# A change to a kernel

A Trainium2 kernel in Tile. Each change is traced through the code before it is run; then its result is given, and at the end why.

## The reference

~~~python
import math
import jax, jax.numpy as jnp
from jax import lax
import numpy as np
D_MODEL = 1024
BATCH = 1
SEQ = 1024
DEPTH = 2
CHUNK = 64
N_A = DEPTH // 2
N_B = DEPTH - N_A
GMLP_BLOCK = 128
GATE_DIM = 2 * D_MODEL
A_GROUPS = 8
A_GROUP_DIM = GATE_DIM // A_GROUPS
B_HEADS = 8
QK_NOPE = 128
QK_ROPE = 64
V_HEAD = 128
Q_LORA = 384
KV_LORA = 256
ROPE_THETA = 10000.0
Q_BLOCK = 128
D_FF = 4 * D_MODEL
EPS = 1e-6
kernel_name = "yoco_gmlp_mla_sqrelu_trunk"
def rmsnorm(x, g):
    xf = x.astype(jnp.float32)
    y = xf * lax.rsqrt(jnp.mean(xf * xf, axis=-1, keepdims=True) + EPS)
    return (y * g.astype(jnp.float32)).astype(x.dtype)
def layernorm(x, g, b):
    xf = x.astype(jnp.float32)
    mu = jnp.mean(xf, axis=-1, keepdims=True)
    var = jnp.mean(jnp.square(xf - mu), axis=-1, keepdims=True)
    y = (xf - mu) * lax.rsqrt(var + EPS)
    return (y * g.astype(jnp.float32) + b.astype(jnp.float32)).astype(x.dtype)
def rope_angles(positions):
    inv_freq = ROPE_THETA ** (-jnp.arange(0, QK_ROPE, 2, dtype=jnp.float32) / QK_ROPE)
    return positions.astype(jnp.float32)[..., None] * inv_freq
def apply_rope(x, ang):
    xf = x.astype(jnp.float32)
    x1, x2 = jnp.split(xf, 2, axis=-1)
    c, s = jnp.cos(ang), jnp.sin(ang)
    return jnp.concatenate([x1 * c - x2 * s, x2 * c + x1 * s], axis=-1).astype(x.dtype)
def chunk_mask(q_idx, k_idx):
    return (k_idx[None, :] // CHUNK) <= (q_idx[:, None] // CHUNK)
def gmlp_mixer(hn, w_in, ln_g, ln_b, w_s, b_s, w_out):
    B, S, _ = hn.shape
    z = jax.nn.gelu(hn @ w_in, approximate=False)
    u, v = jnp.split(z, 2, axis=-1)
    v = layernorm(v, ln_g, ln_b)
    nb = S // GMLP_BLOCK
    vb = v.reshape(B, nb, GMLP_BLOCK, A_GROUPS, A_GROUP_DIM)
    idx = jnp.arange(GMLP_BLOCK)
    ws = jnp.where(chunk_mask(idx, idx)[None], w_s, jnp.zeros_like(w_s))
    sv = jnp.einsum('gij,bnjgc->bnigc', ws, vb) + b_s.T[None, None, :, :, None]
    return (u * sv.reshape(B, S, GATE_DIM)) @ w_out
def shared_latent_kv(h, positions, src_g, w_kv_a, kv_a_g, w_kv_b):
    B, S, _ = h.shape
    hn = rmsnorm(h, src_g)
    ckv = hn @ w_kv_a
    c_kv, k_pe = ckv[..., :KV_LORA], ckv[..., KV_LORA:]
    c_kv = rmsnorm(c_kv, kv_a_g)
    kv = (c_kv @ w_kv_b).reshape(B, S, B_HEADS, QK_NOPE + V_HEAD)
    k_nope, v = kv[..., :QK_NOPE], kv[..., QK_NOPE:]
    k_pe = apply_rope(k_pe, rope_angles(positions))
    return k_nope, k_pe, v
def chunk_causal_mla_attention(q_nope, q_pe, k_nope, k_pe, v):
    B, S, H, _ = q_nope.shape
    nb = S // Q_BLOCK
    qn = q_nope.reshape(B, nb, Q_BLOCK, H, QK_NOPE).transpose(1, 0, 2, 3, 4)
    qp = q_pe.reshape(B, nb, Q_BLOCK, H, QK_ROPE).transpose(1, 0, 2, 3, 4)
    k_idx = jnp.arange(S)
    scale = (QK_NOPE + QK_ROPE) ** -0.5
    def one_block(args):
        qn_b, qp_b, i = args
        s = (jnp.einsum('bqhd,bkhd->bhqk', qn_b, k_nope).astype(jnp.float32)
             + jnp.einsum('bqhd,bkd->bhqk', qp_b, k_pe).astype(jnp.float32)) * scale
        q_idx = i * Q_BLOCK + jnp.arange(Q_BLOCK)
        s = jnp.where(chunk_mask(q_idx, k_idx)[None, None], s, jnp.finfo(jnp.float32).min)
        p = jax.nn.softmax(s, axis=-1).astype(v.dtype)
        return jnp.einsum('bhqk,bkhd->bqhd', p, v)
    out = lax.map(one_block, (qn, qp, jnp.arange(nb)))
    return out.transpose(1, 0, 2, 3, 4).reshape(B, S, H, V_HEAD)
def mla_mixer(hn, kv, positions, w_q_a, q_g, w_q_b, w_o):
    B, S, _ = hn.shape
    k_nope, k_pe, v = kv
    cq = rmsnorm(hn @ w_q_a, q_g)
    q = (cq @ w_q_b).reshape(B, S, B_HEADS, QK_NOPE + QK_ROPE)
    q_nope = q[..., :QK_NOPE]
    q_pe = apply_rope(q[..., QK_NOPE:], rope_angles(positions)[:, :, None, :])
    o = chunk_causal_mla_attention(q_nope, q_pe, k_nope, k_pe, v)
    return o.reshape(B, S, B_HEADS * V_HEAD) @ w_o
def sq_relu_mlp(hn, w1, w2):
    return jnp.square(jax.nn.relu(hn @ w1)) @ w2
def setup_inputs(seed: int = 0) -> dict:
    key = jax.random.key(seed)
    ks = jax.random.split(key, 24)
    def nrm(k, shape, fan_in, mult=1.0):
        return jax.random.normal(k, shape, jnp.float32) * (mult * fan_in ** -0.5)
    def gain(k, shape):
        return 1.0 + 0.05 * jax.random.normal(k, shape, jnp.float32)
    x = jax.random.normal(ks[0], (BATCH, SEQ, D_MODEL), jnp.float32)
    offset = jax.random.randint(ks[1], (BATCH, 1), 0, 4096, dtype=jnp.int32)
    positions = offset + jnp.arange(SEQ, dtype=jnp.int32)[None, :]
    return {
        "x": x,
        "positions": positions,
        "norm_mix_g": gain(ks[2], (DEPTH, D_MODEL)),
        "norm_mlp_g": gain(ks[3], (DEPTH, D_MODEL)),
        "a_w_in": nrm(ks[4], (N_A, D_MODEL, 2 * GATE_DIM), D_MODEL),
        "a_ln_v_g": gain(ks[5], (N_A, GATE_DIM)),
        "a_ln_v_b": 0.02 * jax.random.normal(ks[6], (N_A, GATE_DIM), jnp.float32),
        "a_w_s": nrm(ks[7], (N_A, A_GROUPS, GMLP_BLOCK, GMLP_BLOCK), GMLP_BLOCK, 0.5),
        "a_b_s": 1.0 + 0.1 * jax.random.normal(ks[8], (N_A, A_GROUPS, GMLP_BLOCK), jnp.float32),
        "a_w_out": nrm(ks[9], (N_A, GATE_DIM, D_MODEL), GATE_DIM),
        "b_w_q_a": nrm(ks[10], (N_B, D_MODEL, Q_LORA), D_MODEL),
        "b_q_norm_g": gain(ks[11], (N_B, Q_LORA)),
        "b_w_q_b": nrm(ks[12], (N_B, Q_LORA, B_HEADS * (QK_NOPE + QK_ROPE)), Q_LORA),
        "b_w_o": nrm(ks[13], (N_B, B_HEADS * V_HEAD, D_MODEL), B_HEADS * V_HEAD),
        "kv_src_norm_g": gain(ks[14], (D_MODEL,)),
        "kv_w_a": nrm(ks[15], (D_MODEL, KV_LORA + QK_ROPE), D_MODEL),
        "kv_a_norm_g": gain(ks[16], (KV_LORA,)),
        "kv_w_b": nrm(ks[17], (KV_LORA, B_HEADS * (QK_NOPE + V_HEAD)), KV_LORA),
        "mlp_w1": nrm(ks[18], (DEPTH, D_MODEL, D_FF), D_MODEL),
        "mlp_w2": nrm(ks[19], (DEPTH, D_FF, D_MODEL), D_FF, 0.5),
        "final_norm_g": gain(ks[20], (D_MODEL,)),
    }
def reference(x, positions, norm_mix_g, norm_mlp_g, a_w_in, a_ln_v_g, a_ln_v_b, a_w_s,
              a_b_s, a_w_out, b_w_q_a, b_q_norm_g, b_w_q_b, b_w_o, kv_src_norm_g, kv_w_a,
              kv_a_norm_g, kv_w_b, mlp_w1, mlp_w2, final_norm_g):
    h = x
    kv = None
    for l in range(DEPTH):
        hn = rmsnorm(h, norm_mix_g[l])
        if l < N_A:
            h = h + gmlp_mixer(hn, a_w_in[l], a_ln_v_g[l], a_ln_v_b[l], a_w_s[l],
                               a_b_s[l], a_w_out[l])
        else:
            j = l - N_A
            h = h + mla_mixer(hn, kv, positions, b_w_q_a[j], b_q_norm_g[j], b_w_q_b[j], b_w_o[j])
        h = h + sq_relu_mlp(rmsnorm(h, norm_mlp_g[l]), mlp_w1[l], mlp_w2[l])
        if l == N_A - 1:
            kv = shared_latent_kv(h, positions, kv_src_norm_g, kv_w_a, kv_a_norm_g, kv_w_b)
    return rmsnorm(h, final_norm_g)
_drawn_inputs = setup_inputs
def setup_inputs(seed=0):
    import zlib
    import numpy as np
    out = dict(_drawn_inputs(seed))
    spreads = {}
    factors = {'a_ln_v_g': 4.544,
     'a_ln_v_b': 8.0,
     'b_q_norm_g': 8.0,
     'kv_src_norm_g': 5.178,
     'kv_a_norm_g': 5.189}
    for name, (base, spread) in spreads.items():
        noise = np.random.default_rng([zlib.crc32(name.encode()), seed]).standard_normal(out[name].shape)
        drawn = base * np.exp(spread * noise) if base else spread * noise
        out[name] = __import__('jax').numpy.asarray(drawn.astype(out[name].dtype))
    for name, factor in factors.items():
        out[name] = (out[name] * factor).astype(out[name].dtype)
    return out
~~~

## The kernel

This version passes the check below. Parts that the changes do not touch are left out, as marked.

~~~python
import math
from contextlib import ExitStack
import concourse.bass as bass
import concourse.tile as tile
from concourse import mybir
from concourse.masks import make_identity
from concourse._compat import with_exitstack
F32 = mybir.dt.float32
F32R = mybir.dt.float32r
I32 = mybir.dt.int32
BF16 = mybir.dt.bfloat16
AF = mybir.ActivationFunctionType
# ... lines 13 to 15 left out
DRAM = bass.MemoryType.DRAM
P = 128
S = 1024
D = 1024
NT = S // P
# ... lines 21 to 30 left out
DFF = 4 * D
EPS = 1e-6
THETA = 10000.0
CHUNK = 64
NEG = -3.0e38
N_SLOT = 31
N_W = 6
N_WR = 4
N_ST = 4
N_T2 = 7
def _inv_2pi_pieces(n):
    import numpy as np
    from fractions import Fraction
    pi = Fraction(314159265358979323846264338327950288419716939937510, 10 ** 50)
    rest = 1 / (2 * pi)
    out = []
    for _ in range(n):
# ... lines 48 to 50 left out
        out.append(float(v))
# ... lines 52 to 54 left out
def trunk_kernel(ctx: ExitStack, tc: tile.TileContext, ins, out):
# ... lines 56 to 58 left out
    wp = ctx.enter_context(tc.tile_pool(name="wp", bufs=N_W))
    wrp = ctx.enter_context(tc.tile_pool(name="wrp", bufs=N_WR))
    stp = ctx.enter_context(tc.tile_pool(name="stp", bufs=N_ST))
    t2p = ctx.enter_context(tc.tile_pool(name="t2p", bufs=N_T2))
    dpool = ctx.enter_context(tc.tile_pool(name="dpool", bufs=1, space=DRAM))
    psp = ctx.enter_context(tc.tile_pool(name="psp", bufs=8, space=PSUM))
    uid = [0]
    def nm(s):
        uid[0] += 1
        return f"{s}{uid[0]}"
    def slot(shape, dt, name):
        return act.tile(shape, dt, tag="s", name=nm(name))
    def wslot(shape, dt, name):
        return wp.tile(shape, dt, tag="w", name=nm(name))
    def t2(shape, name, dt=F32):
        return t2p.tile(shape, dt, tag="t2", name=nm(name))
    def ps(name):
        return psp.tile([P, 512], F32, tag="ps", name=nm(name))
    def flat(ap):
        return ap.rearrange("p a b -> p (a b)")
# ... lines 79 to 87 left out
    rows = [
# ... lines 89 to 92 left out
        ("qn", ins["b_q_norm_g"][0], 3), ("kvn", ins["kv_a_norm_g"], 2),
    ]
    nrow = sum(n for _, _, n in rows)
# ... lines 96 to 101 left out
    def load_gains(part):
        grow = t2([nrow, P], "grow")
        n0 = n1 = gcol[part[0][0]]
        for name, ap, n in part:
            nc.scalar.dma_start(grow[n1 - n0:n1 - n0 + n, :], ap.rearrange("(r p) -> r p", p=P))
            n1 += n
        gps = ps("gps")
        nc.tensor.transpose(gps[:, :n1 - n0], grow[:n1 - n0], ident[:n1 - n0, :n1 - n0])
# ... lines 110 to 116 stand in the diff
    load_gains(rows[:1])
    def gain(name, k):
        c = gcol[name] + k
        return gT[:, c:c + 1]
    def rsqrt(dst, src, mult, n):
        xx = cpool.tile([P, 8], F32, tag="rs_x", bufs=2, name=nm("rsx"))[:, :n]
        ii = cpool.tile([P, 8], I32, tag="rs_i", bufs=2, name=nm("rsi"))[:, :n]
        aa = cpool.tile([P, 8], F32, tag="rs_a", bufs=2, name=nm("rsa"))[:, :n]
        yy = cpool.tile([P, 8], F32, tag="rs_y", bufs=2, name=nm("rsy"))[:, :n]
        nc.vector.tensor_scalar(xx, src, mult, EPS, op0=ALU.mult, op1=ALU.add)
        nc.vector.tensor_scalar(ii, xx.bitcast(I32), 1, None, op0=ALU.logical_shift_right)
        nc.vector.tensor_scalar(yy.bitcast(I32), ii, -1.0, float(0x5F3759DF), op0=ALU.mult, op1=ALU.add)
        for it in range(3):
            nc.vector.scalar_tensor_tensor(aa, yy, -0.5, xx, op0=ALU.mult, op1=ALU.mult)
            nc.vector.tensor_tensor(aa, aa, yy, op=ALU.mult)
            nc.vector.scalar_tensor_tensor(dst if it == 2 else yy, aa, 1.5, yy, op0=ALU.add, op1=ALU.mult)
# ... lines 133 to 138 left out
    def bcast_rows(dst, col, j):
        pp = ps("bcp")
        for t in range(4):
            dg = cpool.tile([P, P], F32, tag="dg", bufs=2, name=nm("dg"))
            nc.scalar.mul(dg, ident, col[:, 4 * j + t:4 * j + t + 1])
            nc.tensor.matmul(pp[:, t * P:(t + 1) * P], lhsT=ones, rhs=dg, start=True, stop=True)
        nc.scalar.copy(dst[:, j * 512:(j + 1) * 512], pp)
    def split(hi, lo, src, eng=nc.vector):
        nc.scalar.copy(hi, src)
        eng.tensor_tensor(lo, src, hi.bitcast(F32), op=ALU.subtract)
    def split_gain(hi, lo, src, g):
        nc.scalar.mul(hi, src, g)
        nc.vector.scalar_tensor_tensor(lo, src, g, hi.bitcast(F32), op0=ALU.mult, op1=ALU.subtract)
# ... lines 152 to 165 stand in the diff
        return w
    newest = [None]
# ... lines 168 to 174 stand in the diff
    def load_rows(src, k_par, csl, pool=None):
        shape = [P, 4, csl.stop - csl.start]
        r = slot(shape, F32, "wr") if pool == "s" else wrp.tile(shape, F32, tag="wr", name=nm("wr"))
        nc.sync.dma_start(r, src[k_par][:, :, csl])
# ... lines 179 to 185 stand in the diff
            self.B, self.X = None, {}
        def __getitem__(self, n):
# ... lines 188 to 208 stand in the diff
        lo, hi = slice(0, P), slice(P, 2 * P)
        a, c = ps("a"), ps("c")
# ... lines 211 to 220 stand in the diff
        nc.scalar.copy(o11, a)
        prod(c, w_piece(S1), X[5], True)
        yield 5
# ... lines 224 to 230 stand in the diff
        nc.scalar.copy(o12, a)
        prod(c, w_piece(S2), X[3], False)
        yield 3
        nc.vector.tensor_tensor(o12, c, o12, op=ALU.add)
        finish(0, 1, o12, False)
        prod(a, w_piece(A21), X[7], False)
        yield 7
        nc.vector.tensor_tensor(o22, a, o22, op=ALU.add)
        finish(1, 1, o22, False)
        b = ps("b")
        prod(b, w_piece(A12), X[2], True)
        yield 2
        nc.vector.tensor_tensor(o11, b, o11, op=ALU.add)
        finish(0, 0, o11, False)
        prod(a, w_piece(A22), X[4], False)
        yield 4
        finish(1, 0, a, True)
    def run(g):
        for _ in g:
            pass
# ... lines 251 to 259 stand in the diff
    def rope_tables():
        import numpy as np
        pos = t2([NT, 2, P], "pos")
        pos_i = pos[:, 0].bitcast(I32)
        nc.sync.dma_start(pos_i, ins["positions"].rearrange("o (t p) -> (o t) p", p=P))
        nc.vector.tensor_copy(pos[:, 1], pos_i)
        pps = ps("pps")
        nc.tensor.transpose(pps[:, :NT], pos[:, 1], ident[:NT, :NT])
        posT = cpool.tile([P, NT], F32, name="posT")
        nc.vector.tensor_copy(posT, pps[:, :NT])
        invf = (THETA ** (-np.arange(0, DR, 2) / float(DR))).astype(np.float32)
        fr = slot([P, 4, NT * NF], F32, "rope_f")
        i2 = slot([P, 4, NT * NF], F32R, "rope_i")
        it, rr = i2[:, 0:2].bitcast(I32), i2[:, 2]
        ang, lo, acc, f = (fr[:, i] for i in range(4))
# ... lines 275 to 282 left out
        hi = rr.bitcast(F32)
        nc.vector.tensor_tensor(lo, ang, hi, op=ALU.subtract)
# ... lines 285 to 301 left out
        nc.vector.tensor_scalar(f, acc, 0.25, None, op0=ALU.add)
        wrap(f)
        yield
        nc.scalar.activation(flat(sinT), acc, AF.Sin, scale=2.0 * math.pi)
        nc.scalar.activation(flat(cosT), f, AF.Sin, scale=2.0 * math.pi)
    def rope(dst, src, t0, nt, nh, eng=nc.vector):
# ... lines 308 to 310 left out
        for (p1, p2, op, d) in ((x1, x2, ALU.subtract, dst[:, :, :, 0:NF]), (x2, x1, ALU.add, dst[:, :, :, NF:DR])):
            tt = t2([P, 2, nt, nh, NF], "rt")
# ... lines 313 to 318 left out
    raw0 = {}
    def x_half(j, xt):
        for i in range(2):
            raw0[i, j] = [slot([P, 2, 512], F32, "xr") for _ in range(2)]
            for pp in range(2):
                for p2 in range(2):
                    k = 2 * (2 * pp + p2) + i
                    pt = ps("xtp")
                    for t in range(4):
                        nc.tensor.transpose(pt[:, t * P:(t + 1) * P], xt[t][:, k * P:(k + 1) * P], ident)
                    if p2 == 0:
                        nc.scalar.copy(raw0[i, j][pp][:, p2], pt)
                    else:
                        nc.vector.tensor_copy(raw0[i, j][pp][:, p2], pt)
    def x_keep(j):
        for i in range(2):
            for pp in range(2):
                nc.sync.dma_start(h_d[0][i, j, pp], raw0[i, j][pp])
    def x_norm(j, xt):
        for t in range(4):
            junk = t2([P, D], "junk", BF16)
            nc.scalar.activation(junk, xt[t], AF.Square, accum_out=ssx[:, 4 * j + t:4 * j + t + 1])
        rsqrt(rx[:, 4 * j:4 * j + 4], ssx[:, 4 * j:4 * j + 4], 1.0 / D, 4)
    w_in = by_parity(ins["a_w_in"][0])
    def in_rows(a, csl):
        r = load_rows(w_in, a, csl)
        g = gT[:, gcol["mix0"] + a:gcol["mix0"] + 8:2].unsqueeze(2).broadcast_to([P, 4, 256])
        nc.gpsimd.tensor_tensor(r, r, g, op=ALU.mult)
        return r
    def v_rows(g2, m, a):
        c0 = GATE + g2 * 512 + m * 256
# ... lines 350 to 368 stand in the diff
        R = R_v if g2 == 0 else {(m, a): v_rows(g2, m, a) for a, m in ((0, 0), (1, 0), (0, 1), (1, 1))}
        def tok_prod(o, src, xq, first):
            w = [wslot([P, 4, 256], F32R, "wv") for _ in range(2)]
            split(w[0], w[1], src)
            for t in range(4):
# ... lines 374 to 380 stand in the diff
            return ap.rearrange("p (a b) -> p a b", b=256)
        def v_out(V, m, j, psum=None):
            for t in range(4):
                src = V[:, t, :] if psum is None else psum[t // 2][:, (t % 2) * 256:(t % 2 + 1) * 256]
                nc.scalar.activation(V[:, t, :], src, AF.Gelu, scale=rx[:, 4 * j + t:4 * j + t + 1])
                nc.vector.bn_stats(stats[:, 4 * j + t, 2 * g2 + m, :], V[:, t, :])
            nc.sync.dma_start(v_d[2 * g2 + m, j], V)
        a = [ps("va") for _ in range(2)]
        tok_prod(a, R[0, 0], X0[1], True)
        V11 = slot([P, 4, 256], F32, "V")
        for q in range(2):
            nc.scalar.copy(V11[:, 2 * q:2 * q + 2], bank(a[q]))
        b = [ps("vb") for _ in range(2)]
# ... lines 394 to 424 stand in the diff
        bcast_rows(rbc, rx, j)
    mv = cpool.tile([P, NT, 2], F32, name="mv")
    for t in range(NT):
        nc.vector.bn_aggr(mv[:, t, :], stats[:, t].rearrange("p g s -> p (g s)"))
    rstd = cpool.tile([P, NT], F32, name="rstd")
    rsqrt(rstd, mv[:, :, 1], 1.0, NT)
    def spatial(g):
        wsb = cpool.tile([P, 2, P], F32, tag="wsb", bufs=2, name=nm("wsb"))
        nc.sync.dma_start(wsb[:, 0], ins["a_w_s"][0, g])
        nc.sync.dma_start(wsb[:, 1], ins["a_b_s"][0, g:g + 1].broadcast_to([P, BLK]))
        nc.vector.memset(wsb[0:CHUNK, 0, CHUNK:BLK], 0.0)
        wps = ps("wsp")
        nc.tensor.transpose(wps[:, 0:P], wsb[:, 0], ident)
        wsT = cpool.tile([P, 2, P], F32R, tag="wsT", bufs=2, name=nm("wsT"))
        split(wsT[:, 0], wsT[:, 1], wps[:, 0:P])
        for part in range(2):
            nc.tensor.matmul(wps[:, P:2 * P], lhsT=onesr, rhs=wsT[:, part], start=part == 0, stop=part == 1)
        B2 = cpool.tile([P, 2, P], F32, tag="B2", bufs=2, name=nm("B2"))
        for m in range(2):
            nc.vector.scalar_tensor_tensor(B2[:, m, :], wps[:, P:2 * P], gain("lnb", 2 * g + m), wsb[:, 1],
                                           op0=ALU.mult, op1=ALU.add)
        return wsT, B2
    spat = [spatial(0)]
    for g in range(GROUPS):
        R = [in_rows(a, slice(g * 256, (g + 1) * 256)) for a in range(2)]
        wsT, B2 = spat.pop(0)
        if g + 1 < GROUPS:
            spat.append(spatial(g + 1))
        V = []
        for j in range(2):
            v = slot([P, 4, 256], F32, "V")
            nc.sync.dma_start(v, v_d[g, j])
            for t in range(4):
# ... lines 458 to 464 stand in the diff
                nc.vector.tensor_tensor(u, src, rbc[:, sl], op=ALU.mult)
            else:
                nc.vector.tensor_tensor(u, u, rbc[:, sl], op=ALU.mult)
            nc.scalar.activation(u, u, AF.Gelu)
            vh = wslot([P, 2, 4, P], F32R, "vh")
            split(vh[:, 0], vh[:, 1], V[j][:, :, m * P:(m + 1) * P], nc.gpsimd)
            sv = t2([P, 4, P], "sv")
            for q in range(2):
                pv = ps("svp")
                for t in range(2):
                    for vi in range(2):
                        nc.tensor.matmul(pv[:, t * 256:(t + 1) * 256], lhsT=vh[:, vi, 2 * q + t, :], rhs=flat(wsT),
                                         start=vi == 0, stop=vi == 1)
                pv = pv.rearrange("p (t w b) -> p t w b", t=2, w=2)
                sq = sv[:, 2 * q:2 * q + 2]
                nc.vector.scalar_tensor_tensor(sq, pv[:, :, 1], gain("lng", 2 * g + m),
                                               B2[:, m, :].unsqueeze(1).broadcast_to([P, 2, P]),
# ... lines 482 to 534 stand in the diff
                        nc.scalar.dma_start(hnext[i, j, m // 2][:, m % 2], hn)
# ... lines 536 to 604 stand in the diff
        if (i, p) == (0, 0):
            nc.scalar.activation(ssq[:, sl], hn, AF.Square)
        else:
            sq = t2([P, 512], "sq")
            nc.scalar.activation(sq, hn, AF.Square)
            nc.gpsimd.tensor_tensor(ssq[:, sl], ssq[:, sl], sq, op=ALU.add)
    def collector(gname):
        ssq = cpool.tile([P, S], F32, tag="ssq", name=nm("ssq"))
        order = {}
        def after(i, j, p, hn, x):
            if gname is None:
                nc.scalar.copy(x, hn)
            else:
                nc.scalar.mul(x, hn, gain(gname, 2 * p + i))
            first = order.setdefault(j, (i, p))
            squares(ssq, *((0, j, 0) if first == (i, p) else (1, j, 1)), hn)
        return ssq, after
    class Factors:
        def __init__(self, ssq):
            self.ssq = ssq
            self.r = cpool.tile([P, NT], F32, tag="r", bufs=1, name=nm("r"))
            self.rb = cpool.tile([P, S], F32, tag="rbc", name=nm("rbc"))
        def sums(self, q):
            rsqrt(self.r[:, 4 * q:4 * q + 4], tok_sums(self.ssq, q, "tsum"), 1.0 / D, 4)
        def bcast(self, q):
            bcast_rows(self.rb, self.r, q)
# ... lines 631 to 643 stand in the diff
                j = b ^ 1
                rj = rb[:, j * 512:(j + 1) * 512]
# ... lines 646 to 652 stand in the diff
            n = [next(g) for g in pair][0]
            with tc.issue_after(newest[0]):
                if n in (1, 6):
                    fac.sums(n // 6)
                if n in (3, 2):
                    fac.bcast(3 - n)
        for g in pair:
# ... lines 660 to 666 stand in the diff
        def __init__(self, wsrc, gname, cols, nlat, gn, tag, place):
            self.cols, self.nlat, self.gn, self.tag = cols, nlat, gn, tag
            self.wt = []
            for k in range(NK):
                r = t2([P, cols], tag + "wr")
                nc.sync.dma_start(r, wsrc[k * P:(k + 1) * P, :])
                w = {"wr": lambda: wrp.tile([P, 2, cols], F32R, tag="wr", name=nm("wl")),
                     "w": lambda: wslot([P, 2, cols], F32R, "wl"),
                     "s": lambda: slot([P, 2, cols], F32R, "wl")}[place[k]]()
                split_gain(w[:, 0], w[:, 1], r, gain(gname, k))
                self.wt.append(w)
            self.ss = cpool.tile([P, NT], F32, name=tag + "ss")
            self.rl = cpool.tile([P, NT], F32, name=tag + "rl")
            self.raw = {}
            self.T = [[None, None] for _ in range(nlat // P)]
        def rows(self, j, then=None):
            cols, nlat = self.cols, self.nlat
            for tt in range(4):
                t = 4 * j + tt
                if tt % 2 == 0:
                    self.raw[t // 2] = slot([P, 2, cols], F32, self.tag + "raw")
# ... lines 688 to 694 stand in the diff
                    then()
                rr = self.raw[t // 2][:, t % 2, :]
                nc.scalar.mul(rr, o, rh[:, t:t + 1])
                junk = t2([P, QL], "junk")
                nc.scalar.activation(junk[:, :nlat], rr[:, :nlat], AF.Square, accum_out=self.ss[:, t:t + 1])
        def normalise(self, j):
            nlat = self.nlat
            rsqrt(self.rl[:, 4 * j:4 * j + 4], self.ss[:, 4 * j:4 * j + 4], 1.0 / nlat, 4)
            for t in range(4 * j, 4 * j + 4):
                rr = self.raw[t // 2][:, t % 2, :nlat]
                nc.vector.tensor_scalar(rr, rr, self.rl[:, t:t + 1], None, op0=ALU.mult)
        def turn(self, j):
            for k in range(self.nlat // P):
                pt = ps("ltp")
# ... lines 709 to 726 left out
        for part in range(2):
# ... lines 728 to 734 left out
    class RopeQueries:
        def __init__(self, hh, eng):
            self.eng = eng
            wa, wb = wslot([P, 2, 2, 4 * DR], F32R, "wqp"), wslot([P, 2, 2, 4 * DR], F32R, "wqp")
            self.w = [wa[:, 0], wa[:, 1], wb[:, 0]]
            for k in range(3):
                r = t2([P, 4, DR], "wqr")
                nc.sync.dma_start(r, wqb[:, k, 4 * hh:4 * hh + 4, DN:DN + DR])
                split(self.w[k][:, 0], self.w[k][:, 1], flat(r))
            self.out = [slot([P, S], F32R, "qpe") for _ in range(4)]
# ... lines 745 to 771 left out
        w = stp.tile([shape[0], 2] + shape[1:], F32R, tag="st", name=nm(name))
# ... lines 773 to 812 left out
            w = [stp.tile([P, 3, DN], F32R, tag="st", name=nm("wq")) for _ in range(2)]
# ... lines 814 to 861 left out
    def mix(h, jp, PT):
        vt = vts[h // 2]
        nkb = 2 * jp + 2
        vsl = slice((h % 2) * DV, (h % 2 + 1) * DV)
        po = ps("po")
        for kb in range(nkb):
            q0 = P if kb == nkb - 1 else 0
            c0 = 256 * (kb % 2)
            for ip, (vi, pi) in enumerate(PASSES):
                nc.tensor.matmul(po[:, q0:256], lhsT=vt[kb // 2][:, vi, kb % 2, vsl],
                                 rhs=PT[kb // 2][:, pi, c0:c0 + 256 - q0],
                                 start=(kb == 0 and ip == 0), stop=(kb == nkb - 1 and ip == 2))
        if (h, jp // 2) not in ofs:
            ofs[h, jp // 2] = [t2([P, 512], "of"), 0]
        of = ofs[h, jp // 2]
# ... lines 877 to 883 stand in the diff
    def first_half():
        for i in range(2):
            X2[i, 0] = quarter(raw2[i, 0])
        L["kv"] = Latent(ins["kv_w_a"], "src", KVL + DR, KVL, "kvn", "kv", ["s"] * 8)
    mlp(0, raw1, fac1, h_d[1], h_d[2], after2, raw2, rope_tables(), first_half)
# ... lines 889 to 891 left out
    lq = Latent(ins["b_w_q_a"][0], "mix1", QL, QL, "qn", "q", ["w"] * 4 + ["wr"] * 4)
    kv.rows(0, lambda: factors(0))
    for i in range(2):
        X2[i, 1] = quarter(raw2[i, 1])
    lq.rows(0)
    kx = rope_key(kv.raw, 0)
# ... lines 898 to 905 left out
    wv, wk, wk1 = values_w(0), keys_w(0), keys_w(1)
# ... lines 907 to 912 left out
    kts[0] = project(wk, ckvT, "kt")
# ... lines 914 to 921 left out
    steps = [(h, jp) for h in range(H) for jp in range(NT // 2)]
    prob = {st: [] for st in steps}
    scores(*steps[0], prob[steps[0]], 0)
    scores(*steps[0], prob[steps[0]], 1)
    rq.rotate(1)
    raw3 = {}
# ... lines 928 to 934 stand in the diff
        if n == 28:
            next(w_o)
        if nxt is None:
            next(w_o)
        if at == 3:
            PT = turn(jp, prob.pop((h, jp)))
        if nxt:
            scores(*nxt, prob[nxt], 0)
        if at < 3:
            PT = turn(jp, prob.pop((h, jp)))
        if nxt:
            scores(*nxt, prob[nxt], 1)
        mix(h, jp, PT)
# ... lines 948 to 990 left out
    def after4(i, j, p, hn, x, half=None):
# ... lines 992 to 1036 left out
~~~

## The check

Each version is built for the chip and then run in the instruction-level simulator with its race detector on. The run must end, and the outputs must be finite and agree with the reference within bounds. A version can fail by a data race, a semaphore race, a deadlock, NaN or inf, wrong values, a read of memory that it has not written, or a refusal by the build. The simulator fills memory that was never written with NaN and refuses most reads of bytes that still belong to an earlier tile. Tile gives a tile its slot at its first write; tiles of one tag take their slots in the order in which the code first writes them, while other ready work may be reordered; a deadlock over slots is found when the kernel is built.

## Change 1, to the kernel above

~~~diff
--- before.py
+++ after.py
@@ -110,7 +110,7 @@
         nc.vector.tensor_copy(gT[:, n0:n1], gps[:, :n1 - n0])
     xin = ins["x"].rearrange("o (t p) d -> (o t) p d", p=P)
     xt = []
-    for t in range(4):
+    for t in range(4, NT):
         xx = slot([P, D], F32, "x")
         nc.sync.dma_start(xx, xin[t])
         xt.append(xx)
@@ -152,14 +152,14 @@
     PASSES = ((0, 0), (0, 1), (1, 0))
     def quarter(raw):
         q = []
-        for p in range(4):
-            x = slot([P, 2, 512], F32R, "xq")
-            split(x[:, 0], x[:, 1], raw[p // 2][:, p % 2])
-            q.append(x)
+        for r in raw:
+            x = [slot([P, 2, 512], F32R, "xq") for _ in range(2)]
+            split(flat(x[0]), flat(x[1]), flat(r))
+            q += [[part[:, p] for part in x] for p in range(2)]
         return q
-    def tsum(dst, a, b, op, engines=None):
-        for x, y, z, e in zip(dst, a, b, engines or (nc.vector, nc.vector)):
-            e.tensor_tensor(flat(x), flat(y), flat(z), op=op)
+    def tsum(dst, a, b):
+        for x, y, z in zip(dst, a, b):
+            nc.vector.tensor_tensor(flat(x), flat(y), flat(z), op=ALU.subtract)
     def w_piece(src):
         w = wslot([P, 2, 4, P], F32R, "w")
         split(w[:, 0], w[:, 1], src)
@@ -168,7 +168,7 @@
     def prod(o, w, xq, first):
         for p in range(4):
             for ip, (wi, xi) in enumerate(PASSES):
-                mm = nc.tensor.matmul(o, lhsT=w[:, wi, p, :], rhs=xq[p][:, xi, :],
+                mm = nc.tensor.matmul(o, lhsT=w[:, wi, p, :], rhs=xq[p][xi],
                                       start=first and p == 0 and ip == 0, stop=p == 3 and ip == 2,
                                       skip_group_check=True)
         newest[0] = mm.ins
@@ -179,7 +179,6 @@
         return r
     def by_parity(w):
         return w.rearrange("(p i q) c -> i q p c", i=2, q=P)
-    TENG = (nc.vector, nc.gpsimd)
     class Resident:
         def __init__(self, raw, flip):
             self.raw, self.flip = raw, flip
@@ -188,21 +187,21 @@
             f, raw = self.flip, self.raw
             if n not in self.X:
                 if n in (1, 2, 3):
-                    self.X[n] = quarter(raw[{1: (f, f), 2: (1 - f, f), 3: (1 - f, 1 - f)}[n]])
+                    self.X[n] = quarter(raw[{1: (0, f), 2: (1, f), 3: (1, 1 - f)}[n]])
                     return self.X[n]
                 if self.B is None:
-                    self.B = {(a, b): raw[(a ^ f, b ^ f)] for a in range(2) for b in range(2)}
+                    self.B = {(a, b): raw[(a, b ^ f)] for a in range(2) for b in range(2)}
                 B = self.B
                 if n == 5:
                     T1 = [slot([P, 2, 512], F32, "T1") for _ in range(2)]
-                    tsum(T1, B[0, 1], B[0, 0], ALU.subtract, TENG)
+                    tsum(T1, B[0, 1], B[0, 0])
                     B[0, 0] = T1
                 elif n == 6:
-                    tsum(B[0, 0], B[1, 1], B[0, 0], ALU.subtract, TENG)
+                    tsum(B[0, 0], B[1, 1], B[0, 0])
                 elif n == 7:
-                    tsum(B[0, 1], B[1, 1], B[0, 1], ALU.subtract, TENG)
+                    tsum(B[0, 1], B[1, 1], B[0, 1])
                 elif n == 4:
-                    tsum(B[0, 0], B[1, 0], B[0, 0], ALU.subtract, TENG)
+                    tsum(B[0, 0], B[1, 0], B[0, 0])
                 self.X[n] = quarter(B[0, 1] if n == 7 else B[0, 0])
             return self.X[n]
     def pair_block(X, R, finish):
@@ -211,10 +210,10 @@
         A11, A21, A12, A22 = R[0][:, :, lo], R[0][:, :, hi], R[1][:, :, lo], R[1][:, :, hi]
         w1 = w_piece(A11)
         S1 = stp.tile([P, 4, P], F32, tag="st", name=nm("S1"))
-        nc.gpsimd.tensor_tensor(S1, A21, A22, op=ALU.add)
+        nc.vector.tensor_tensor(S1, A21, A22, op=ALU.add)
         S2 = stp.tile([P, 4, P], F32, tag="st", name=nm("S2"))
-        nc.gpsimd.tensor_tensor(S2, S1, A11, op=ALU.subtract)
-        nc.gpsimd.tensor_tensor(A21, A11, A21, op=ALU.subtract)
+        nc.vector.tensor_tensor(S2, S1, A11, op=ALU.subtract)
+        nc.vector.tensor_tensor(A21, A11, A21, op=ALU.subtract)
         prod(a, w1, X[1], True)
         yield 1
         o11 = t2([P, 512], "o11")
@@ -224,7 +223,7 @@
         o22 = t2([P, 512], "o22")
         nc.scalar.copy(o22, c)
         w6 = w_piece(S2)
-        nc.gpsimd.tensor_tensor(S2, A12, S2, op=ALU.subtract)
+        nc.vector.tensor_tensor(S2, A12, S2, op=ALU.subtract)
         prod(a, w6, X[6], False)
         yield 6
         o12 = t2([P, 512], "o12")
@@ -251,9 +250,37 @@
     def scratch(n, name):
         return dpool.tile([n, 2, 2, 2, P, 2, 512], F32, name=name)
     h_d = [scratch(1, f"h_d{i}")[0] for i in range(4)]
-    y_d = [scratch(4, f"y_d{i}") for i in range(2)]
-    g_d = scratch(2, "g_d")
-    o_d = scratch(1, "o_d")
+    class Seven:
+        def __init__(self, nch, flip, name):
+            self.d = dpool.tile([nch, 7, 2, P, 2, 512], F32, name=name)
+            self.flip = flip
+            self.got = {}
+        def store(self, n, f, t):
+            nc.sync.dma_start(self.d[f // 4, n - 1, f % 4 // 2][:, f % 2], t)
+        def put(self, f, i, j, t):
+            b = j ^ self.flip
+            B = self.got.setdefault(f, {})
+            B[i, b] = t
+            if (i, b) != (0, 1):
+                self.store({(0, 0): 1, (1, 0): 2, (1, 1): 3}[i, b], f, t)
+            def minus(n, x, y, into=None):
+                t = t2([P, 512], f"T{n}") if into is None else into
+                nc.vector.tensor_tensor(t, x, y, op=ALU.subtract)
+                self.store(n, f, t)
+                B[n] = t
+            if 5 not in B and (0, 0) in B and (0, 1) in B:
+                minus(5, B[0, 1], B[0, 0], B[0, 1] if 7 in B else None)
+            if 7 not in B and (0, 1) in B and (1, 1) in B:
+                minus(7, B[1, 1], B[0, 1], B[0, 1] if 5 in B else None)
+            if 6 not in B and 5 in B and 7 in B:
+                minus(6, B[1, 1], B[5], B[1, 1])
+            if 4 not in B and 6 in B and (1, 0) in B:
+                minus(4, B[1, 0], B[6])
+            if 4 in B:
+                del self.got[f]
+    y_q = [Seven(4, 1, f"y_d{i}") for i in range(2)]
+    g_q = Seven(2, 1, "g_d")
+    o_q = Seven(1, 1, "o_d")
     NF = DR // 2
     cosT = cpool.tile([P, NT, NF], F32, name="cosT")
     sinT = cpool.tile([P, NT, NF], F32, name="sinT")
@@ -350,19 +377,19 @@
         return in_rows(a, slice(c0, c0 + 256))
     R_v = {(m, a): v_rows(0, m, a) for a, m in ((0, 0),)}
     xt2 = []
-    for t in range(4, NT):
+    for t in range(4):
         xx = slot([P, D], F32, "x")
         nc.sync.dma_start(xx, xin[t])
         xt2.append(xx)
     R_v.update({(m, a): v_rows(0, m, a) for a, m in ((1, 0), (0, 1), (1, 1))})
-    x_half(0, xt)
-    X0 = Resident(raw0, 0)
+    x_half(1, xt)
+    X0 = Resident(raw0, 1)
     X0[1], X0[2]
+    x_keep(1)
+    x_half(0, xt2)
     x_keep(0)
-    x_half(1, xt2)
-    x_keep(1)
-    x_norm(0, xt)
-    x_norm(1, xt2)
+    x_norm(1, xt)
+    x_norm(0, xt2)
     v_d = dpool.tile([GROUPS, 2, P, 4, 256], F32, name="v_d")
     stats = cpool.tile([P, NT, GROUPS, 6], F32, name="stats")
     for g2 in range(GROUPS // 2):
@@ -374,7 +401,7 @@
                 oo = o[t // 2][:, (t % 2) * 256:(t % 2 + 1) * 256]
                 for p in range(4):
                     for ip, (wi, xi) in enumerate(((0, 0), (1, 0), (0, 1))):
-                        nc.tensor.matmul(oo, lhsT=xq[p][:, xi, t * P:(t + 1) * P], rhs=w[wi][:, p, :],
+                        nc.tensor.matmul(oo, lhsT=xq[p][xi][:, t * P:(t + 1) * P], rhs=w[wi][:, p, :],
                                          start=first and t % 2 == 0 and p == 0 and ip == 0,
                                          stop=p == 3 and ip == 2, skip_group_check=True)
         def bank(ap):
@@ -394,31 +421,31 @@
         tok_prod(b, R[0, 1], X0[2], True)
         for q in range(2):
             nc.vector.tensor_tensor(V11[:, 2 * q:2 * q + 2], bank(b[q]), V11[:, 2 * q:2 * q + 2], op=ALU.add)
-        v_out(V11, 0, 0)
+        v_out(V11, 0, 1)
         S1 = wslot([P, 4, 256], F32, "vS1")
-        nc.gpsimd.tensor_tensor(S1, R[1, 0], R[1, 1], op=ALU.add)
+        nc.vector.tensor_tensor(S1, R[1, 0], R[1, 1], op=ALU.add)
         c = [ps("vc") for _ in range(2)]
         tok_prod(c, S1, X0[5], True)
         V22 = slot([P, 4, 256], F32, "V")
         for q in range(2):
             nc.scalar.copy(V22[:, 2 * q:2 * q + 2], bank(c[q]))
-        nc.gpsimd.tensor_tensor(S1, S1, R[0, 0], op=ALU.subtract)
+        nc.vector.tensor_tensor(S1, S1, R[0, 0], op=ALU.subtract)
         tok_prod(a, S1, X0[6], False)
         V12 = slot([P, 4, 256], F32, "V")
         for q in range(2):
             nc.scalar.copy(V12[:, 2 * q:2 * q + 2], bank(a[q]))
-        nc.gpsimd.tensor_tensor(R[0, 0], R[0, 0], R[1, 0], op=ALU.subtract)
+        nc.vector.tensor_tensor(R[0, 0], R[0, 0], R[1, 0], op=ALU.subtract)
         tok_prod(a, R[0, 0], X0[7], False)
         for q in range(2):
             nc.vector.tensor_tensor(V22[:, 2 * q:2 * q + 2], bank(a[q]), V22[:, 2 * q:2 * q + 2], op=ALU.add)
-        v_out(V22, 1, 1)
+        v_out(V22, 1, 0)
         tok_prod(a, R[1, 1], X0[4], False)
-        v_out(slot([P, 4, 256], F32, "V"), 1, 0, a)
-        nc.gpsimd.tensor_tensor(S1, R[0, 1], S1, op=ALU.subtract)
+        v_out(slot([P, 4, 256], F32, "V"), 1, 1, a)
+        nc.vector.tensor_tensor(S1, R[0, 1], S1, op=ALU.subtract)
         tok_prod(c, S1, X0[3], False)
         for q in range(2):
             nc.vector.tensor_tensor(V12[:, 2 * q:2 * q + 2], bank(c[q]), V12[:, 2 * q:2 * q + 2], op=ALU.add)
-        v_out(V12, 0, 1)
+        v_out(V12, 0, 0)
         if g2 == 0:
             load_gains(rows[1:])
     for j in range(2):
@@ -458,7 +485,8 @@
                 nc.vector.tensor_scalar(v[:, t, :], v[:, t, :], mv[:, 4 * j + t, 0:1], rstd[:, 4 * j + t:4 * j + t + 1],
                                         op0=ALU.subtract, op1=ALU.mult)
             V.append(v)
-        def gate(m, j, u, in_psum):
+        def gate(m, b, u, in_psum):
+            j = b ^ 1
             sl = slice(j * 512, (j + 1) * 512)
             if in_psum:
                 src, u = u, t2([P, 512], "u")
@@ -482,53 +510,56 @@
                                                op0=ALU.mult, op1=ALU.add)
                 nc.vector.scalar_tensor_tensor(sq, pv[:, :, 0], gain("lng", 2 * g + m), sq, op0=ALU.mult, op1=ALU.add)
             nc.vector.tensor_tensor(u, u, flat(sv), op=ALU.mult)
-            nc.sync.dma_start(g_d[g // 4, m, j, g % 4 // 2][:, g % 2], u)
+            g_q.put(g, m, j, u)
         run(pair_block(X0, R, gate))
-    def down(acc, y, nch, wsrc, hprev, hnext, after, order=(1, 2, 5, 6, 7, 4, 3), last=None, rpool=(None, "s"),
+    GIVES = {1: ((0, 0),), 2: ((0, 0),), 5: ((1, 1), (0, 1)), 6: ((0, 1),), 7: ((1, 1),), 4: ((1, 0),), 3: ((0, 1),)}
+    def down(acc, y, wsrc, hprev, hnext, after, order=(1, 2, 5, 3, 6, 7, 4), rpool=("s", None), last=None,
              halves=False):
         waiting = []
-        def load_acc(i, j):
+        nch, flip = y.d.shape[0], y.flip
+        chained = order.index(3) == order.index(5) + 1
+        gives = dict(GIVES)
+        if chained:
+            gives[5] = ((1, 1),)
+        ends = {c: max((order.index(n), n) for n in gives if c in gives[n])[1] for c in ((0, 0), (0, 1), (1, 0), (1, 1))}
+        def load_acc(i, b):
+            j = b ^ flip
             acc[i, j] = [slot([P, 2, 512], F32, "acc") for _ in range(2)]
             for pp in range(2):
                 nc.sync.dma_start(acc[i, j][pp], hprev[i, j, pp])
         def flush():
             while waiting:
                 after(*waiting.pop(0))
+        lo, hi = slice(0, P), slice(P, 2 * P)
         for ch in range(nch):
             wk = by_parity(wsrc[ch * 1024:(ch + 1) * 1024])
-            B, R = {}, []
-            def loadB(i, j):
-                B[i, j] = []
+            R = {}
+            def loadQ(n):
+                q = []
                 for pp in range(2):
                     r = slot([P, 2, 512], F32, "yr")
-                    nc.sync.dma_start(r, y[ch, i, j, pp])
-                    B[i, j].append(r)
-            def loadR(m):
-                R.append([load_rows(wk, a, slice(m * 256, (m + 1) * 256), rpool[m // 2]) for a in range(2)])
-            loadB(0, 0)
-            loadR(0)
-            if ch == 0:
-                load_acc(0, 0)
-            loadR(1)
-            loadB(*((1, 0) if order[1] == 2 else (0, 1)))
-            loadR(2)
-            loadR(3)
+                    nc.sync.dma_start(r, y.d[ch, n - 1, pp])
+                    q.append(r)
+                return q
+            def loadR(m, a):
+                R[m, a] = load_rows(wk, a, slice(m * 256, (m + 1) * 256), rpool[a])
+            Q = {order[0]: loadQ(order[0])}
+            for m in range(4):
+                loadR(m, 0)
+                if ch == 0 and m == 1:
+                    load_acc(0, 0)
+            Q[order[1]] = loadQ(order[1])
+            for m in range(4):
+                loadR(m, 1)
             if ch == 0:
                 yield
-            def load_rest():
-                if ch == 0:
-                    load_acc(1, 1)
-                    load_acc(0, 1)
-                loadB(*((0, 1) if order[1] == 2 else (1, 0)))
-                loadB(1, 1)
-                if ch == 0:
-                    load_acc(1, 0)
-            lo, hi = slice(0, P), slice(P, 2 * P)
             a = [ps("da") for _ in range(4)]
-            def put(i, j, m, src, last):
+            S, c = {}, {}
+            def put(i, b, m, src, final):
+                j = b ^ flip
                 x = acc[i, j][m // 2][:, m % 2]
                 flush()
-                if last and ch == nch - 1:
+                if final and ch == nch - 1:
                     hn = t2([P, 512], "hn")
                     nc.vector.tensor_tensor(hn, src, x, op=ALU.add)
                     if hnext is not None:
@@ -536,69 +567,55 @@
                     waiting.append((i, j, m, hn, x))
                 else:
                     nc.vector.tensor_tensor(x, src, x, op=ALU.add)
-            for n in order:
+            def piece(n, m):
+                A11, A21, A12, A22 = R[m, 0][:, :, lo], R[m, 0][:, :, hi], R[m, 1][:, :, lo], R[m, 1][:, :, hi]
                 if n == 5:
-                    tsum(B[0, 0], B[0, 1], B[0, 0], ALU.subtract, TENG)
-                elif n == 6:
-                    tsum(B[0, 0], B[1, 1], B[0, 0], ALU.subtract, TENG)
-                elif n == 7:
-                    tsum(B[0, 1], B[1, 1], B[0, 1], ALU.subtract, TENG)
-                elif n == 4:
-                    tsum(B[1, 0], B[1, 0], B[0, 0], ALU.subtract, TENG)
-                xq = quarter(B[{2: (1, 0), 7: (0, 1), 4: (1, 0), 3: (1, 1)}.get(n, (0, 0))])
-                if halves and ch == nch - 1 and n == 3:
-                    ws, os = [], []
-                    for m in range(4):
-                        A12 = R[m][1][:, :, lo]
-                        nc.gpsimd.tensor_tensor(A12, A12, R[m][0][:, :, lo], op=ALU.subtract)
-                        ws.append(w_piece(A12))
-                        os.append(ps("dc"))
+                    S[m] = stp.tile([P, 4, P], F32, tag="st", name=nm("S"))
+                    nc.vector.tensor_tensor(S[m], A21, A22, op=ALU.add)
+                    w = w_piece(S[m])
+                    nc.vector.tensor_tensor(S[m], S[m], A11, op=ALU.subtract)
+                    return w
+                if n == 3:
+                    nc.vector.tensor_tensor(A21, A11, A21, op=ALU.subtract)
+                    nc.vector.tensor_tensor(A11, A12, S[m], op=ALU.subtract)
+                return w_piece({1: A11, 2: A12, 3: A11, 4: A22, 6: S.get(m), 7: A21}[n])
+            for at, n in enumerate(order):
+                xq = quarter(Q.pop(n))
+                if at + 2 < len(order):
+                    Q[order[at + 2]] = loadQ(order[at + 2])
+                if halves and ch == nch - 1 and at == len(order) - 1:
+                    ws = [piece(n, m) for m in range(4)]
                     for half in range(2):
                         sl = slice(half * 256, (half + 1) * 256)
                         for m in range(4):
                             for p in range(4):
                                 for ip, (wi, xi) in enumerate(PASSES):
-                                    nc.tensor.matmul(os[m][:, sl], lhsT=ws[m][:, wi, p, :], rhs=xq[p][:, xi, sl],
-                                                     start=half == 0 and p == 0 and ip == 0, stop=p == 3 and ip == 2,
-                                                     skip_group_check=True)
+                                    nc.tensor.matmul(a[m][:, sl], lhsT=ws[m][:, wi, p, :], rhs=xq[p][xi][:, sl],
+                                                     start=False, stop=p == 3 and ip == 2, skip_group_check=True)
                             flush()
-                            x = acc[0, 1][m // 2][:, m % 2, sl]
+                            x = acc[1, flip][m // 2][:, m % 2, sl]
                             hn = t2([P, 256], "hn")
-                            nc.vector.tensor_tensor(hn, os[m][:, sl], x, op=ALU.add)
-                            waiting.append((0, 1, m, hn, x, half))
+                            nc.vector.tensor_tensor(hn, a[m][:, sl], x, op=ALU.add)
+                            waiting.append((1, flip, m, hn, x, half))
                     break
                 for m in range(4):
-                    A11, A21, A12, A22 = R[m][0][:, :, lo], R[m][0][:, :, hi], R[m][1][:, :, lo], R[m][1][:, :, hi]
-                    if n == 5:
-                        S1 = stp.tile([P, 4, P], F32, tag="st", name=nm("S1"))
-                        nc.gpsimd.tensor_tensor(S1, A21, A22, op=ALU.add)
-                        nc.gpsimd.tensor_tensor(A21, A11, A21, op=ALU.subtract)
-                        nc.gpsimd.tensor_tensor(A11, S1, A11, op=ALU.subtract)
-                    elif n == 3:
-                        nc.gpsimd.tensor_tensor(A12, A12, A11, op=ALU.subtract)
-                    w = w_piece({1: A11, 2: A12, 6: A11, 7: A21, 4: A22, 3: A12}.get(n) if n != 5 else S1)
-                    o = a[m] if n in (1, 6, 7, 4) else ps("dc")
-                    prod(o, w, xq, n not in (6, 7, 4))
-                    if n == 1:
-                        put(0, 0, m, o, False)
-                    elif n == 2:
-                        put(0, 0, m, o, True)
-                    elif n == 5:
-                        put(1, 1, m, o, False)
-                        put(0, 1, m, o, False)
-                    elif n == 6:
-                        put(0, 1, m, o, False)
-                    elif n == 7:
-                        put(1, 1, m, o, True)
-                    elif n == 4:
-                        put(1, 0, m, o, True)
+                    w = piece(n, m)
+                    if n in (1, 6, 7, 4):
+                        o = a[m]
+                    elif n == 3 and chained:
+                        o = c[m]
                     else:
-                        put(0, 1, m, o, True)
-                    if last is not None and ch == nch - 1 and n == order[-1] and m == 1:
+                        o = c[m] = ps("dc")
+                    prod(o, w, xq, n in (1, 2, 5) or (n == 3 and not chained))
+                    for i, b in gives[n]:
+                        put(i, b, m, o, ends[i, b] == n)
+                    if last is not None and ch == nch - 1 and at == len(order) - 1 and m == 1:
                         last()
                 yield
-                if n == 1:
-                    load_rest()
+                if ch == 0 and at == 0:
+                    load_acc(1, 1)
+                    load_acc(0, 1)
+                    load_acc(1, 0)
         flush()
     def squares(ssq, i, j, p, hn):
         sl = slice(j * 512, (j + 1) * 512)
@@ -631,13 +648,13 @@
     ssq1, after1 = collector("mlp0")
     fac1 = Factors(ssq1)
     raw1 = {}
-    run(down(raw1, g_d, 2, ins["a_w_out"][0], h_d[0], h_d[1], after1))
+    run(down(raw1, g_q, ins["a_w_out"][0], h_d[0], h_d[1], after1))
     def mlp(l, raw, fac, hprev, hnext, after, acc, between=iter(()), last=None, halves=False):
         w1 = by_parity(ins["mlp_w1"][l])
         X = Resident(raw, 1)
         rb = fac.rb
         def block(f):
-            R = [load_rows(w1, a ^ 1, slice(f * 256, (f + 1) * 256)) for a in range(2)]
+            R = [load_rows(w1, a, slice(f * 256, (f + 1) * 256)) for a in range(2)]
             def relu2(m, b, z, in_psum):
                 if f > 1:
                     next(between, None)
@@ -646,7 +663,7 @@
                 y = t2([P, 512], "y") if in_psum else z
                 nc.vector.scalar_tensor_tensor(y, z, 0.0, rj, op0=ALU.max, op1=ALU.mult)
                 nc.scalar.activation(y, y, AF.Square)
-                nc.sync.dma_start(y_d[l][f // 4, m, j, f % 4 // 2][:, f % 2], y)
+                y_q[l].put(f, m, j, y)
             return pair_block(X, R, relu2)
         pair = block(0), block(1)
         for _ in range(7):
@@ -660,7 +677,7 @@
             run(g)
         for f in range(2, DFF // 256):
             run(block(f))
-        run(down(acc, y_d[l], 4, ins["mlp_w2"][l], hprev, hnext, after, last=last, halves=halves))
+        run(down(acc, y_q[l], ins["mlp_w2"][l], hprev, hnext, after, last=last, halves=halves))
     rh = cpool.tile([P, NT], F32, name="rh")
     X2, raw2 = {}, {}
     class Latent:
@@ -688,7 +705,7 @@
                 o = ps("lps")[:, :cols]
                 for k in range(NK):
                     for ip, (wi, xi) in enumerate(((0, 0), (1, 0), (0, 1))):
-                        nc.tensor.matmul(o, lhsT=X2[k % 2, j][k // 2][:, xi, tt * P:(tt + 1) * P],
+                        nc.tensor.matmul(o, lhsT=X2[k % 2, j][k // 2][xi][:, tt * P:(tt + 1) * P],
                                          rhs=self.wt[k][:, wi, :],
                                          start=k == 0 and ip == 0, stop=k == NK - 1 and ip == 2)
                 if tt == 0 and then is not None:
@@ -877,7 +894,7 @@
         nc.scalar.copy(of[0][:, (jp % 2) * 256:(jp % 2 + 1) * 256], po[:, :256])
         of[1] += 1
         if of[1] == 2:
-            nc.scalar.dma_start(o_d[0, h % 2, jp // 2, h // 4][:, h // 2 % 2], of[0])
+            o_q.put(h // 2, h % 2, jp // 2, of[0])
     kts, qts, vts, qpe = {}, {}, {}, []
     ssq2, after2 = collector(None)
     L = {}
@@ -928,7 +945,7 @@
     w = {}
     ssq3, after3 = collector("mlp1")
     fac3 = Factors(ssq3)
-    w_o = down(raw3, o_d, 1, ins["b_w_o"][0], h_d[2], h_d[3], after3, (1, 5, 2, 6, 7, 4, 3), rpool=("s", "s"))
+    w_o = down(raw3, o_q, ins["b_w_o"][0], h_d[2], h_d[3], after3, (1, 5, 3, 6, 7, 2, 4), ("s", "s"))
     for n, (h, jp) in enumerate(steps):
         at = n % 4
         nxt = steps[n + 1] if n + 1 < len(steps) else None
~~~

### Trace

1. The hunks, in order.
 - `xt` loads tokens 4–7 (tag "s").
 - `quarter` makes one hi tile and one lo tile per raw tile.
 - `tsum` is always subtract on VectorE.
 - `prod` indexes `xq[p][xi]`.
 - `TENG` goes.
 - `Resident` flips the column half only.
 - `pair_block` sums move from GpSimd to VectorE.
 - `Seven` replaces `y_d`, `g_d` and `o_d` with DRAM `[nch,7,2,P,2,512]` and adds t2 tiles.
 - The x order is swapped, and `X0` has flip 1.
 - `v_out` indices swap j.
 - `gate` uses `j = b ^ 1`.
 - `down` is rewritten: new order, `GIVES`, chained `c[m]`, `S[m]` in "st", `loadQ`, rpool by a.
 - `mlp` rows lose `a ^ 1`.
 - Latent indexing changes.
 - `mix` calls `o_q.put`.
 - `w_o` has order (1,5,3,6,7,2,4).

2. `quarter`. Does any product read the wrong part? For raw tile 0, `x[0]` is hi for p 0 and 1, and `x[1]` is lo. The list entry is `[hi[:, p], lo[:, p]]`, so `xq[p][xi]` is `[P,512]`, the operand that `x[:, xi]` gave before. Slot count: 2 per raw tile, 4 per quarter, 4 KiB each, as before. The halves path slices `xq[p][xi][:, sl]`, and Latent and `tok_prod` index the same way. Closed for the printed users.

3. `Resident`. With f=1, `B[a,b] = raw[a, b^1]`. X1 = `raw[0,1]`, X2 = `raw[1,1]`, X3 = `raw[1,0]`, which are B00, B10 and B11. X5 = B01−B00 goes in fresh T1 tiles, X6 = B11−T1 in place, X7 = B11−B01 in place over raw, and X4 = B10−X6. The row index is no longer flipped, and `mlp` now loads row parity `a`, not `a ^ 1`. The x and g paths never flipped rows. The pairing of rows holds.

4. Column order in the first layer. `x_half(1, xt)` gets tokens 4–7 and fills `raw0[i,1]` before `X0[1]`, `X0[2]` read it; `raw0[0,0]` comes from `xt2` before X5. `x_keep(0)` precedes the in-place X7, and Tile orders that write after the DMA read. `v_out`: V11 is b=0, so j=1; V22 is b=1, so j=0; the product after X4 is C(1,0), so j=1; V12 gives j=0. All four agree with the diff. `x_norm(1, xt)` writes columns 4–7 of `ssx`, matching its tokens.

5. `Seven.put` from `pair_block`. The finish order is (0,1), (1,1), (0,0), (1,0).
 - (0,1): nothing is stored.
 - (1,1): stores 3, and T7 = B11−B01 goes to a new t2.
 - (0,0): stores 1; 5 goes over `B[0,1]`, which is free because 7 has read it; 6 = B11−B5 goes over `B[1,1]` after store 3 read it.
 - (1,0): stores 2, and T4 = B10−B6 is new.
 
 The seven stored operands equal X1 to X7 of step 3. All indices n−1 = 0..6 get written. For f=15 the address is chunk 3, pp 1, half 1. Closed.

6. Do t2's 7 slots deadlock in the interleaved pair? After round 4 each block holds o11, o22 and o12, six in all. In round 6 block 0's T7 takes the seventh; it has no reader after its store, so block 1's T7 gets that slot once the DMA ends. In round 7 the in-place writes need none and o11 is released. The last finishes need y and T4, with o22 still held per block. `relu2` allocates nothing else, and `between` is not called for f 0 and 1. Tight, but no cycle appears.

7. `down` algebra. P1 is in `a[m]` and goes to (0,0). P2 goes to (0,0). P5 goes into `c[m]` and to (1,1). n=3 runs with `first` false on the same `c[m]`, so it holds P5+P3 and goes to (0,1). Then `a` becomes P1+P6 for (0,1), +P7 for (1,1), and +P4 for (1,0). With X4's sign this is C11, C12, C22 and C21. The Trainium skill's PSUM page says a matmul without the first flag adds where the bit is set and permits a synchronised read mid-group; n=5 set all 512 columns of that bank, and no other tile shares it.

8. Weights. n=5: S = A21+A22, split, then S −= A11. n=3: A21 = A11−A21, then A11 = A12−S. Its other use, n=1, is past. n=6 takes S, n=7 takes A21, and n=2 takes the untouched A12 even in the late position of `w_o`. Both orders place 3 before 7. Four S tiles are live from 5 to 6, against `N_ST = 4`; nothing printed in `down` asks for a fifth between.

9. PSUM banks. Between n=5 and n=3, `a` and `c` hold 8 of 8. Does anything ask for a ninth there? Final puts before then are those of n=2; their remaining flush comes at n=5, m=0, when only five banks are held. 5 and 3 add no final puts in the last chunk. n=6 starts after c[0..3] are read. What runs between `w_o`'s later yields lies in left-out lines.

10. `ends`: (0,0)→2, (0,1)→6, (1,1)→7, (1,0)→4. `first_half` runs at n=4, m=1; j=0 is b=1, finished at 7 and flushed at n=4, m=0. The halves path writes `acc[1, flip]`, which is (1, b=0), i.e. j=1. Its matmuls use start False on `a[m]`, which holds the partial sum. `after4` is left out.

11. "s" slots in `down`: R 4 (8 in `w_o`), acc 8, two Q pairs 4, quarters 4 to 8, so at most 28 of 31. "wr" takes R[m,1], four of 4.

12. `o_q` timing. For head pair f the order is (0,1), (0,0), (1,1), (1,0): T5 is new because 7 is absent, 7 goes over B01, 6 over B11, 4 is new. `next(w_o)` at n=28 loads Q1 and Q5; both for f=3 were stored at n=27 (h=6, jp=3). At n=31 it loads Q3, stored at n=29. Q6 is loaded on the following resume and was also written at n=29. Operands 2 and 4 come after the loop, past the n=31 mix. No load precedes its writer.

13. Engine legality. GpSimd sums become VectorE sums on SBUF fp32, and `put` adds one PSUM and one SBUF input, within the skill's one-PSUM-input limit for VectorE.

14. Weighing. No certain fault was found. The riskiest new accesses are the n=3 accumulation onto `c[m]` with all eight banks held, closed by `o = c[m]` with `first` false, and the seventh t2 slot, closed by T7's lack of later readers. Left-out users of banks and t2 leave some doubt, most of it a slot deadlock. The forecast is a pass.

Verdict before the run: it passes the check (chance of passing: 79 in 100).

### Result

The version passed the check. It also gave the right result on a Trainium2 chip.

## Why change 1 passed

A near version produced NaN or inf:

~~~text
NonfiniteError: o_d_109 has 65536 nan elements, 50%
~~~

From that version to this one:

~~~diff
--- before.py
+++ after.py
@@ -35,8 +35,8 @@
 NEG = -3.0e38
 N_SLOT = 31
-N_W = 5
+N_W = 6
 N_WR = 4
 N_ST = 4
-N_T2 = 9
+N_T2 = 7
 def _inv_2pi_pieces(n):
     import numpy as np
@@ -264,15 +264,15 @@
             if (i, b) != (0, 1):
                 self.store({(0, 0): 1, (1, 0): 2, (1, 1): 3}[i, b], f, t)
-            def minus(n, x, y, inplace=False):
-                t = x if inplace else t2([P, 512], f"T{n}")
+            def minus(n, x, y, into=None):
+                t = t2([P, 512], f"T{n}") if into is None else into
                 nc.vector.tensor_tensor(t, x, y, op=ALU.subtract)
                 self.store(n, f, t)
                 B[n] = t
+            if 5 not in B and (0, 0) in B and (0, 1) in B:
+                minus(5, B[0, 1], B[0, 0], B[0, 1] if 7 in B else None)
             if 7 not in B and (0, 1) in B and (1, 1) in B:
-                minus(7, B[1, 1], B[0, 1])
-            if 5 not in B and 7 in B and (0, 0) in B:
-                minus(5, B[0, 1], B[0, 0], True)
-            if 6 not in B and 5 in B:
-                minus(6, B[1, 1], B[5], True)
+                minus(7, B[1, 1], B[0, 1], B[0, 1] if 5 in B else None)
+            if 6 not in B and 5 in B and 7 in B:
+                minus(6, B[1, 1], B[5], B[1, 1])
             if 4 not in B and 6 in B and (1, 0) in B:
                 minus(4, B[1, 0], B[6])
@@ -576,9 +576,8 @@
                     nc.vector.tensor_tensor(S[m], S[m], A11, op=ALU.subtract)
                     return w
-                if n == 7:
+                if n == 3:
                     nc.vector.tensor_tensor(A21, A11, A21, op=ALU.subtract)
-                elif n == 3:
-                    nc.vector.tensor_tensor(A12, A12, S[m], op=ALU.subtract)
-                return w_piece({1: A11, 2: A12, 3: A12, 4: A22, 6: S[m] if m in S else None, 7: A21}[n])
+                    nc.vector.tensor_tensor(A11, A12, S[m], op=ALU.subtract)
+                return w_piece({1: A11, 2: A12, 3: A11, 4: A22, 6: S.get(m), 7: A21}[n])
             for at, n in enumerate(order):
                 xq = quarter(Q.pop(n))
~~~

The place most likely to break is `w_o`'s early prefetch. At n == 28 `next(w_o)` loads Q1 and, through `Q[order[1]] = loadQ(order[1])`, Q5, before the mixes of h = 7. The load is correct only if operand 5 of head pair f = 3 is already stored.

`mix` completes that pair as (0,1) at n = 25, (0,0) at 27, (1,1) at 29 and (1,0) at 31. Here `if 5 not in B and (0, 0) in B and (0, 1) in B:` stores 5 at n = 27, before the load in program order, so Tile orders the load after it.

The near version asked `7 in B` for operand 5. Operand 7 needs (1,1), so 5 was stored at n = 29, after the load had been written into the program. The pp = 1 tile of Q5 holds f = 2 and f = 3, [128, 2, 512] = 131072 elements; the f = 3 half, 128 × 512 = 65536, was unwritten. That is the message's count and its 50%. The message does not name the load, but count, tensor and lines fit.

The deciding rule comes from the code and the check: a load placed before its store has nothing to wait for, and the simulator fills memory that was never written with NaN.

The trace in hindsight. Step 12 decided it: "both for f=3 were stored at n=27", one iteration before the load at n = 28; recounted, this holds, as do Q3 and Q6 at n = 29. Step 14 ranked the c[m] accumulation and the seventh t2 slot as riskiest, while the near run failed at the o_d prefetch. The pass settles for the build and simulator the doubts left on banks (step 9), `after4` (step 10) and t2 slots, all of which rested partly on left-out lines; the chip run gave the right result too.

To carry over. When a change moves derived operands into a DRAM scratch that a generator prefetches between loop steps, place each store's trigger and each load on the same loop index and check that every slice is stored first.
